# A change to a kernel

A Trainium2 kernel in Tile. Each change is traced through the code before it is run; then its result is given, and at the end why.

## The reference

~~~python
import numpy as np
def setup_inputs():
    n_experts, capacity, hidden, expert_hidden = 8, 256, 512, 2048
    return {
        "x": np.random.randn(n_experts, capacity, hidden).astype(np.float32),
        "w1": np.random.randn(n_experts, hidden, expert_hidden).astype(np.float32),
        "w2": np.random.randn(n_experts, expert_hidden, hidden).astype(np.float32),
        "b1": np.random.randn(n_experts, expert_hidden).astype(np.float32),
        "b2": np.random.randn(n_experts, hidden).astype(np.float32),
    }
def reference(x: np.ndarray, w1: np.ndarray, w2: np.ndarray,
              b1: np.ndarray, b2: np.ndarray) -> np.ndarray:
    h = np.matmul(x, w1) + b1[:, np.newaxis, :]
    h = np.maximum(h, 0)
    return (np.matmul(h, w2) + b2[:, np.newaxis, :]).astype(np.float32)
import numpy as _np_drawn
_drawn = setup_inputs
def setup_inputs():
    _np_drawn.random.seed(5911908)
    return _drawn()
~~~

## The kernel

This version passes the check below.

~~~python
from contextlib import ExitStack
import concourse.bass as bass
import concourse.tile as tile
from concourse import bass_utils, mybir
from concourse._compat import with_exitstack
@with_exitstack
def kernel_body(
    ctx: ExitStack,
    tc: tile.TileContext,
    x: bass.AP,
    w1: bass.AP,
    w2: bass.AP,
    b1: bass.AP,
    b2: bass.AP,
    out: bass.AP,
):
    nc = tc.nc
    fp32 = mybir.dt.float32
    fp16 = mybir.dt.float16
    relu = mybir.ActivationFunctionType.Relu
    PE = mybir.EngineType.PE
    E, T, H = x.shape
    M = w1.shape[2]
    P = 128
    nTB = T // P
    nKC = H // P
    nJ = M // P
    half = nJ // 2
    B = 32
    nB = P // B
    LAG = 3
    NW = 3
    NPH = 4
    GROUPS = {0: 4, 4: 2}
    HALVED = (E - 2, E - 1)
    X_LOADS = {2: 2, 4: 4}
    group_of = {first + i: (first, n) for first, n in GROUPS.items() for i in range(n)}
    def sbuf(name, shape, dtype):
        return ctx.enter_context(nc.sbuf_tensor(name, shape, dtype))
    def sem(name):
        return ctx.enter_context(nc.semaphore(name=name))
    ones1 = sbuf("ones1", [1, P], fp16)
    warm = sbuf("warm", [1, P], fp16)
    b2_sb = sbuf("b2_sb", [1, E * H], fp16)
    b1_rows = sbuf("b1_rows", [E * nB, M // nB], fp32)
    b1T = sbuf("b1T", [P, nJ * B + nB - 1], fp32)
    w1_sb = sbuf("w1_sb", [P, NW * nKC * M], fp16)
    w2_sb = sbuf("w2_sb", [P, NW * nJ * H], fp16)
    xT = sbuf("xT", [P, 2 * nKC * T], fp16)
    hT = sbuf("hT", [P, (LAG + 1) * nJ * T], fp16)
    x32 = [sbuf(f"x32_{e}", [P, nTB, H], fp32) for e in range(2)]
    x16 = {}
    for e in range(2):
        x16[e] = (sbuf(f"x_{e}", [P, nTB, H], fp16), 0, nTB)
    x_group = {}
    for first, n in X_LOADS.items():
        R = n * T // P
        x_group[first] = sbuf(f"x_{first}", [P, R, H], fp16)
        for i in range(n):
            x16[first + i] = (x_group[first], i * (P // n), R)
    results = {}
    for first, n in GROUPS.items():
        t = sbuf(f"out_{first}", [P, n * nTB, H], fp32)
        for i in range(n):
            results[first + i] = t
    results[E - 2], results[E - 1] = x32
    ph = ctx.enter_context(nc.psum_tensor("ph", [P, NPH, H], fp32))
    po = ctx.enter_context(nc.psum_tensor("po", [P, 2 * nTB * H], fp32))
    landed = {}
    def load(engine, key, **kw):
        landed[key] = sem(f"d_{key}")
        engine.dma_start(**kw).then_inc(landed[key], 16)
    s_xT = sem("xT")
    s_ph = sem("ph")
    s_credit = sem("ph_free")
    s_po = sem("po")
    s_out = [sem(f"out{tb}") for tb in range(nTB)]
    s_go = sem("weights")
    s_last = sem("last_stores")
    nc.vector.sem_inc(s_last, 16 * len(HALVED))
    def transposes(e):
        t, p0, R = x16[e]
        n = R // nTB
        if e >= 2:
            first = max(f for f in X_LOADS if f <= e)
            nc.vector.wait_ge(landed[f"x{first}"], 16)
            nc.vector.wait_ge(s_ph, nJ * (e - 1))
        mine = xT[:, e % 2 * nKC * T : (e % 2 + 1) * nKC * T].rearrange("p (kc t) -> p kc t", kc=nKC)
        last = None
        for g in range(T // R // B):
            src = t[p0 + B * g : p0 + B * (g + 1)]
            for b in range(nB):
                block = src[:, :, b * (H // nB) : (b + 1) * (H // nB)].rearrange(
                    "p (n tb) (i kc) -> p tb kc n i", tb=nTB, kc=nKC)
                dst = mine[b * B : (b + 1) * B].rearrange(
                    "p kc (tb g i n) -> p tb g kc n i", tb=nTB, i=B, n=n)
                if n == 1:
                    last = nc.vector.transpose(out=dst[:, :, g, :, 0, :], in_=block[:, :, :, 0, :])
                    continue
                for tb in range(nTB):
                    last = nc.vector.transpose(out=dst[:, tb, g], in_=block[:, tb])
        return last
    nc.vector.memset(ones1[:], 1.0)
    tc.keep_in_program_order(nc.scalar.activation(out=warm[:], in_=ones1[:], func=relu))
    tc.keep_in_program_order(nc.scalar.dma_start(
        out=b1_rows[:], in_=b1.rearrange("e (b i) -> (e b) i", b=nB)))
    for e in range(2):
        nc.sync.dma_start(out=x32[e][:], in_=x[e].rearrange("(p tb) h -> p tb h", tb=nTB))
    for e in range(2):
        nc.vector.tensor_copy(out=x16[e][0][:], in_=x32[e][:])
        if e == 0:
            transposes(e)
    for b in range(nB):
        nc.vector.transpose(
            out=b1T[b * B : (b + 1) * B, nB - 1 - b : nB - 1 - b + nJ * B],
            in_=b1_rows[:].rearrange("r (i j) -> r j i", j=nJ),
        )
    section = ctx.enter_context(ExitStack())
    by_hand = section.enter_context(tc.tile_critical(
        sync_engine=mybir.EngineType.SP, no_gpsimd_drain=True))
    def load_x(first):
        n = X_LOADS[first]
        R = n * T // P
        load(nc.gpsimd, f"x{first}", out=x_group[first][:],
             in_=x[first : first + n].rearrange("e (p r) h -> (e p) r h", r=R))
    def load_w1(e):
        if e >= NW:
            nc.gpsimd.wait_ge(s_ph, nJ * (e - NW + 1))
        at = e % NW * nKC * M
        load(nc.gpsimd, f"w1_{e}",
             out=w1_sb[:, at : at + nKC * M].rearrange("p (kc m) -> p kc m", kc=nKC),
             in_=w1[e].rearrange("(p kc) m -> p kc m", kc=nKC))
    def load_w2(e):
        if e >= NW:
            nc.gpsimd.wait_ge(s_po, nTB * (e - NW + 1))
        dst = w2_sb[:, e % NW * nJ * H : (e % NW + 1) * nJ * H].rearrange("p (j h) -> p j h", j=nJ)
        src = w2[e].rearrange("(p j) h -> p j h", j=nJ)
        size = half if e in HALVED else nJ
        for lo in range(0, nJ, size):
            load(nc.gpsimd, f"w2_{e}_{lo}", out=dst[:, lo : lo + size], in_=src[:, lo : lo + size])
    def flush(first):
        n = GROUPS[first]
        for tb in range(nTB):
            nc.gpsimd.wait_ge(s_out[tb], first + n)
        load(nc.gpsimd, f"out{first}", in_=results[first][:],
             out=out[first : first + n].rearrange("e (p r) h -> (e p) r h", r=n * nTB))
    load_w1(0)
    load(nc.gpsimd, "b2", out=b2_sb[:],
         in_=b2.rearrange("e h -> (e h)").rearrange("(o f) -> o f", o=1))
    for s in range(1, E + LAG - 1):
        if s < E:
            if s in X_LOADS:
                load_x(s)
            load_w1(s)
        if s >= LAG:
            load_w2(s - LAG)
    load_w2(E - 1)
    tc.wait_critical_data_deps()
    for first in GROUPS:
        flush(first)
    nc.vector.sem_inc(s_last, -16 * len(HALVED))
    nc.vector.sem_inc(s_xT, 1)
    def evict(e, tb):
        engine = nc.scalar if tb else nc.vector
        copy = nc.scalar.copy if tb else nc.vector.tensor_copy
        first, n = group_of.get(e, (e, 1))
        rows = P // n
        at = (e - first) * rows
        engine.wait_ge(s_po, nTB * e + tb + 1)
        for k in range(n):
            bank = (e % 2 * nTB + tb) * H
            last = copy(out=results[e][at : at + rows, k * nTB + tb, :],
                        in_=po[k * rows : (k + 1) * rows, bank : bank + H])
        last.then_inc(s_out[tb], 1)
    for s in range(E + LAG):
        if s + 1 < E:
            transposes(s + 1).then_inc(s_xT, 1)
        if s >= LAG:
            evict(s - LAG, 0)
    for s in range(E + LAG):
        if s < E:
            split = group_of.get(s, (s, 1))[1]
            if s > LAG:
                nc.scalar.wait_ge(s_po, nTB * (s - LAG))
            for j in range(nJ):
                at = (s % (LAG + 1) * nJ + j) * T
                bias_at = j * B + s * nB + nB - 1
                nc.scalar.wait_ge(s_ph, nJ * s + j + 1)
                nc.scalar.activation(
                    out=hT[:, at : at + T].rearrange("p (tb k i) -> p tb k i", tb=nTB, k=split),
                    in_=ph[:, j % NPH, 0:T].rearrange("p (tb i k) -> p tb k i", tb=nTB, k=split),
                    func=relu,
                    bias=b1T[:, bias_at : bias_at + 1],
                    scale=1.0,
                ).then_inc(s_credit, 1)
        if s >= LAG:
            evict(s - LAG, 1)
    def go(key, n=1):
        nc.sync.wait_ge(landed[key], 16)
        nc.sync.sem_inc(s_go, n)
    def store(e, p0, p1, engine):
        dst = out[e].rearrange("(p r) h -> p r h", r=nTB)
        engine.dma_start(out=dst[p0:p1], in_=results[e][p0:p1]).then_inc(s_last, 16)
    for s in range(E + LAG):
        if s == 0:
            nc.sync.wait_ge(landed["b2"], 16)
        if s < E:
            nc.sync.wait_ge(s_xT, s + 1)
            go(f"w1_{s}")
        e = s - LAG
        if e >= 2:
            for tb in range(nTB):
                nc.sync.wait_ge(s_out[tb], e - 1)
        if e >= 0 and e not in HALVED:
            go(f"w2_{e}_0", 2)
        elif e == E - 2:
            go(f"w2_{e}_0")
            go(f"w2_{e}_{half}")
        elif e == E - 1:
            go(f"w2_{e}_0")
            for tb in range(nTB):
                nc.sync.wait_ge(s_out[tb], e)
            store(E - 2, 0, P, nc.sync)
            go(f"w2_{e}_{half}")
    for tb in range(nTB):
        nc.sync.wait_ge(s_out[tb], E)
    store(E - 1, 0, P, nc.sync)
    for first in GROUPS:
        nc.sync.wait_ge(landed[f"out{first}"], 16)
    nc.tensor.sem_inc(s_credit, NPH)
    def take(s, n=1):
        nc.tensor.wait_ge(s, n).then_inc(s, -n)
    def at(value, most):
        return nc.tensor.snap(value.with_bounds(min_val=0, max_val=most))
    with nc.Fori(0, E + LAG, 1, engines=[PE]) as s:
        nc.tensor.wait_ge(s_credit, NPH)
        w_at = at(s % NW * (nKC * M), (NW - 1) * nKC * M)
        with nc.tensor.If(s < E):
            x_at = at((s & 1) * (nKC * T), nKC * T)
            take(s_go)
            with nc.Fori(w_at, w_at + nJ, half, engines=[PE]) as w_from:
                w_from = w_from.with_bounds(min_val=0, max_val=(NW - 1) * nKC * M + half)
                for j in range(half):
                    for kc in range(nKC):
                        last = nc.tensor.matmul(
                            ph[:, j % NPH, 0:T],
                            w1_sb[:, bass.ds(w_from + (kc * M + j), P, nJ)],
                            xT[:, bass.ds(x_at + kc * T, T)],
                            start=(kc == 0),
                            stop=(kc == nKC - 1),
                        )
                        if kc == 0:
                            last.wait_op(s_credit, j + 1, "sem-ge")
                    last.then_inc(s_ph, 1)
                nc.tensor.sem_inc(s_credit, -half)
        with nc.tensor.If(s >= LAG):
            b_at = at((s - LAG) * H, (E - 1) * H)
            h_at = at(((s + 1) & LAG) * (nJ * T), LAG * nJ * T)
            p_at = at(((s + 1) & 1) * (nTB * H), nTB * H)
            for lo in range(0, nJ, half):
                take(s_go)
                with nc.Fori(h_at, h_at + T, P, engines=[PE]) as h_from:
                    h_from = h_from.with_bounds(min_val=0, max_val=LAG * nJ * T + T - P)
                    o_at = at(p_at + (h_from & P) * (H // P), (2 * nTB - 1) * H)
                    bank = po[:, bass.ds(o_at, H)]
                    if lo == 0:
                        nc.tensor.matmul(bank, ones1[:], b2_sb[:, bass.ds(b_at, H)],
                                         start=True, stop=False)
                    for j in range(lo, lo + half):
                        last = nc.tensor.matmul(
                            bank,
                            hT[:, bass.ds(h_from + j * T, P)],
                            w2_sb[:, bass.ds(w_at + j * H, H)],
                            start=False,
                            stop=(j == nJ - 1),
                        )
                    if lo:
                        last.then_inc(s_po, 1)
    section.close()
    landing = nc.sync.nop().wait_op(s_last, 16 * len(HALVED), "sem-ge")
    tc.add_manual_dep(landing.ins, by_hand.name, mybir.DependencyInfo(
        mybir.DependencyClass.NoSync, mybir.DependencyReason.DATA), reason="behind the section")
_INS = ['x', 'w1', 'w2', 'b1', 'b2']
_OUTS = [((8, 256, 512), 'float32')]
def kernel(**inputs):
    import numpy as _np
    import concourse.bacc as _bacc
    import concourse.tile as _tile
    from concourse import mybir as _mybir
    from concourse.bass_utils import run_bass_kernel_spmd as _run
    nc = _bacc.Bacc("TRN2", target_bir_lowering=False, num_devices=1)
    arrays, args = {}, []
    for name in _INS:
        a = _np.ascontiguousarray(inputs[name])
        if a.dtype.kind in "iu":
            a = a.astype(_np.int64)
        arrays[f"in_{name}_dram"] = a
        args.append(nc.dram_tensor(f"in_{name}_dram", a.shape, _mybir.dt.from_np(a.dtype), kind="ExternalInput").ap())
    for i, (shape, dtype) in enumerate(_OUTS):
        dt = _mybir.dt.from_np(_np.dtype(dtype))
        args.append(nc.dram_tensor(f"out_{i}_dram", shape, dt, kind="ExternalOutput").ap())
    with _tile.TileContext(nc) as tc:
        kernel_body(tc, *args)
    r = _run(nc, [arrays], core_ids=[0])
    got = tuple(r.results[0][f"out_{i}_dram"] for i in range(len(_OUTS)))
    return got[0]
~~~

## The check

Each version is built for the chip and then run in the instruction-level simulator with its race detector on. The run must end, and the outputs must be finite and agree with the reference within bounds. A version can fail by a data race, a semaphore race, a deadlock, NaN or inf, wrong values, a read of memory that it has not written, or a refusal by the build. The simulator fills memory that was never written with NaN and refuses most reads of bytes that still belong to an earlier tile. Tile gives a tile its slot at its first write; tiles of one tag take their slots in the order in which the code first writes them, while other ready work may be reordered; a deadlock over slots is found when the kernel is built. The race detector takes semaphore waits and drains, with what follows from them, as order. Queue order serves between TensorE's matmuls and transposes, except in the row-tile case below; on another engine it does not order a compute instruction's write after an earlier compute instruction's read, whatever the distance. It also counts as data races, when nothing orders them, two engines on one PSUM bank and 32-partition quadrant, reads included; two matmuls from different row tiles of one tiling mode into one bank and quadrant; and two Pool instructions in which different Q7 cores both read or both write the same 16 partitions, the cores being counted from each operand's start partition. A wait on an engine's compute instruction covers its earlier compute instructions. Most reads of SBUF or PSUM bytes last written under another tensor's name are refused, padding included.

## Change 1, to the kernel above

~~~diff
--- before.py
+++ after.py
@@ -26,6 +26,7 @@
     nKC = H // P
     nJ = M // P
     half = nJ // 2
+    FIRST = 12
     B = 32
     nB = P // B
     LAG = 3
@@ -135,9 +136,9 @@
             nc.gpsimd.wait_ge(s_po, nTB * (e - NW + 1))
         dst = w2_sb[:, e % NW * nJ * H : (e % NW + 1) * nJ * H].rearrange("p (j h) -> p j h", j=nJ)
         src = w2[e].rearrange("(p j) h -> p j h", j=nJ)
-        size = half if e in HALVED else nJ
-        for lo in range(0, nJ, size):
-            load(nc.gpsimd, f"w2_{e}_{lo}", out=dst[:, lo : lo + size], in_=src[:, lo : lo + size])
+        cuts = (0, FIRST, nJ) if e in HALVED else (0, nJ)
+        for lo, hi in zip(cuts, cuts[1:]):
+            load(nc.gpsimd, f"w2_{e}_{lo}", out=dst[:, lo:hi], in_=src[:, lo:hi])
     def flush(first):
         n = GROUPS[first]
         for tb in range(nTB):
@@ -212,16 +213,16 @@
             for tb in range(nTB):
                 nc.sync.wait_ge(s_out[tb], e - 1)
         if e >= 0 and e not in HALVED:
-            go(f"w2_{e}_0", 2)
+            go(f"w2_{e}_0", 2 * nTB)
         elif e == E - 2:
             go(f"w2_{e}_0")
-            go(f"w2_{e}_{half}")
+            go(f"w2_{e}_{FIRST}", 2 * nTB - 1)
         elif e == E - 1:
             go(f"w2_{e}_0")
             for tb in range(nTB):
                 nc.sync.wait_ge(s_out[tb], e)
             store(E - 2, 0, P, nc.sync)
-            go(f"w2_{e}_{half}")
+            go(f"w2_{e}_{FIRST}", 2 * nTB - 1)
     for tb in range(nTB):
         nc.sync.wait_ge(s_out[tb], E)
     store(E - 1, 0, P, nc.sync)
@@ -257,25 +258,23 @@
             b_at = at((s - LAG) * H, (E - 1) * H)
             h_at = at(((s + 1) & LAG) * (nJ * T), LAG * nJ * T)
             p_at = at(((s + 1) & 1) * (nTB * H), nTB * H)
-            for lo in range(0, nJ, half):
+            with nc.Fori(h_at, h_at + T, P, engines=[PE]) as h_from:
+                h_from = h_from.with_bounds(min_val=0, max_val=LAG * nJ * T + T - P)
+                bank = po[:, bass.ds(p_at + (h_from & P) * (H // P), H)]
                 take(s_go)
-                with nc.Fori(h_at, h_at + T, P, engines=[PE]) as h_from:
-                    h_from = h_from.with_bounds(min_val=0, max_val=LAG * nJ * T + T - P)
-                    o_at = at(p_at + (h_from & P) * (H // P), (2 * nTB - 1) * H)
-                    bank = po[:, bass.ds(o_at, H)]
-                    if lo == 0:
-                        nc.tensor.matmul(bank, ones1[:], b2_sb[:, bass.ds(b_at, H)],
-                                         start=True, stop=False)
-                    for j in range(lo, lo + half):
-                        last = nc.tensor.matmul(
-                            bank,
-                            hT[:, bass.ds(h_from + j * T, P)],
-                            w2_sb[:, bass.ds(w_at + j * H, H)],
-                            start=False,
-                            stop=(j == nJ - 1),
-                        )
-                    if lo:
-                        last.then_inc(s_po, 1)
+                nc.tensor.matmul(bank, ones1[:], b2_sb[:, bass.ds(b_at, H)],
+                                 start=True, stop=False)
+                for j in range(nJ):
+                    if j == FIRST:
+                        take(s_go)
+                    last = nc.tensor.matmul(
+                        bank,
+                        hT[:, bass.ds(h_from + j * T, P)],
+                        w2_sb[:, bass.ds(w_at + j * H, H)],
+                        start=False,
+                        stop=(j == nJ - 1),
+                    )
+                last.then_inc(s_po, 1)
     section.close()
     landing = nc.sync.nop().wait_op(s_last, 16 * len(HALVED), "sem-ge")
     tc.add_manual_dep(landing.ins, by_hand.name, mybir.DependencyInfo(
~~~

### Trace

1. Hunks in order.
   - `FIRST = 12` is a new Python constant.
   - `load_w2`: the loads of experts 6 and 7 are cut at j = 12 instead of j = 8. Keys become `w2_6_0`, `w2_6_12`, `w2_7_0`, `w2_7_12`.
   - SP section: amounts added to `s_go` become 4 for a whole load, and 1 then 3 for a cut one.
   - PE section: the outer Python loop over `lo` goes. One `Fori` over the two token blocks holds a bias matmul, 16 accumulating matmuls, two `take(s_go)` and one increment of `s_po`. The address of `bank` is no longer passed through `at`.

2. Load shapes. nJ = 2048/128 = 16. `zip(cuts, cuts[1:])` with (0, 12, 16) gives (0,12) and (12,16); with (0, 16) it gives (0,16). `dst[:, lo:hi]` and `src[:, lo:hi]` have equal shapes, [128, 12, 512] and [128, 4, 512]. Together they cover all of slot e % 3. Both are cast loads from fp32 to fp16 issued on `nc.gpsimd`, the engine the Trainium skill requires for a DMA cast. Each load has its own semaphore, so no two loads in flight share a count.

3. Are all keys that SP waits on created? `go(f"w2_{e}_0")` exists for every e, and `go(f"w2_{e}_{FIRST}")` asks for `w2_6_12` and `w2_7_12`, which `load` writes into `landed`. No `w2_{e}_{half}` lookup remains. `half` itself still serves the w1 loop.

4. Token count on `s_go`. PE per w1 expert: one take. PE per w2 expert: two trips, each with one take at the top and one at `j == FIRST`, so 4. SP per w1: 1. SP per w2: `2 * nTB` = 4, or 1 + (2·2 − 1) = 4. Over the run SP adds 8 + 32 = 40, and PE removes 8 + 32 = 40. Nothing is left over and nothing is short.

5. Can a token stand for the wrong load? SP issues its waits and increments in one sequence, and PE takes in one sequence.
   - s = 0: SP adds 1 for w1_0; PE takes 1.
   - s = 3: SP adds 1 (w1_3), then 4 (w2_0); PE takes 1, then top, j = 12, top, j = 12.
   - s = 4: w1_4 adds 1 and w2_1 adds 4. If SP runs ahead, the value merely stacks. The n-th take still needs at least n tokens to have been posted, and the n-th token comes after the proper `wait_ge(landed[key], 16)`.
   - s = 9 (expert 6): the first token comes after j 0–11 landed. The next three come after `w2_6_12`. Trip 0 top uses token 1, trip 0 at j = 12 uses token 2, and trip 1 uses tokens 3 and 4.
   - s = 10 (expert 7): the same split.

   Trip 1 reads all 16 blocks only after trip 0 has consumed the token of the second load. Every increment of `s_go` is SP's and every decrement is PE's, in matching sequence, so a semaphore race finds no second producer.

6. Does the pause in the middle of an accumulation make a cycle? At s = 10, SP posts the first token, then waits `s_out[tb] >= 7`, which needs expert 6 evicted. Expert 6's `s_po` increments come from PE at s = 9, before expert 7. Its tokens were posted at SP step 9. Vector evicts tb 0 and Scalar tb 1 on `s_po >= 13` and `>= 14`. Neither needs anything of expert 7, so SP proceeds to `w2_7_12`. Pool issues all w2 loads before `flush`; `load_w2(7)` waits only for `s_po >= 10`, expert 4. No cycle appears.

7. PSUM order in the new nest. `start=True` comes once per bank, in the bias matmul, followed by 16 matmuls with `start=False`, the last with `stop`. Each trip finishes its own 2 KiB bank before the next begins. The clear by the starting matmul covers only that bank, so the other trip's sums are untouched. Formerly two groups were open at once in two banks; now one is.

8. Could PE write a bank while an evictor reads it? Trip 0 increments `s_po` before trip 1 runs, so Vector may now read tb 0 during trip 1. For even e, tb 0 is po columns 0–511 and tb 1 is 512–1023; for odd e, 1024–1535 and 1536–2047. These are different banks. The next writer of the same bank is expert e + 2, whose first token follows SP's `s_out[tb] >= e + 1` for both tb. That wait still precedes the first `go` of w2, and the bias matmul sits after the top take.

9. Who relies on the meaning of `s_po`? `load_w2(e)` waits 2(e − 2), that is both increments of expert e − 3; the last increment sits on trip 1's final matmul, after every read of that weight slot. Scalar's `s_po >= 2(s − 3)` before reuse of an hT slot means expert s − 4 is complete in both blocks. Evict waits 2e + 1 and 2e + 2, matching trip 0 and trip 1 in order. Matmuls complete in program order, per the Trainium skill, so an increment on the last covers the group.

10. The new address. `p_at` is 0 or 1024. `h_at` is a multiple of 4096, so `h_from & 128` is 0 or 128, and times 4 gives 0 or 512. The greatest start is 1536, plus 512 = 2048, exactly the width of po. Is the unsnapped expression stale? `p_at` is snapped and `h_from` is the loop's value, used unsnapped as `h_from + j * T` in the same body. Whether the builder deduces the bound of the masked term without `with_bounds` is not visible. A mask by 128 of a nonnegative value has the natural bound 128, which fits exactly.

11. Matmul operands: hT [128, 128], w2 [128, 512], both fp16, output 512 fp32 in one bank; bias contraction over one partition. Legal and unchanged. The largest `h_from` is 12416, plus 15·256 + 128 = 16384, the width of hT. The largest w2 read is 2·8192 + 15·512 + 512 = 24576, also the width.

12. Weighing. Tokens balance and keep their order, banks stay apart, and no wait lost its meaning. The riskiest new access is the read of w2 blocks 12–15 of experts 6 and 7, closed by `if j == FIRST:` with `take(s_go)` against the `go` of `w2_{e}_{FIRST}`. The remaining doubt is a refusal over the bounds of the unsnapped bank address. The version is expected to pass.

Verdict before the run: it passes the check (chance of passing: 82 in 100).

### Result

The version passed the check. It also gave the right result on a Trainium2 chip.

## Why change 1 passed

A near version failed with a data race:

~~~text
PsumBankConflict: PSUM bank conflict (core 0): PE WRITE(po) and the earlier DVE READ(po) both use PSUM bank 6, partitions 0-31, and nothing orders them: the earlier instruction is DVE instruction #116 and engine PE is only synchronized with DVE instructions through #115.
Prior Instruction I-233 : DVE TensorCopy wait:S[po]>=7 out=[dt.float32@out_0_set+393216:[[4096, 32], [1, 512]]] in=[dt.float32@po_set+1024:[[2048, 32], [1, 512]]] 
[cut]
~~~

From that version to this one:

~~~diff
--- before.py
+++ after.py
@@ -262,8 +262,9 @@
                 h_from = h_from.with_bounds(min_val=0, max_val=LAG * nJ * T + T - P)
                 bank = po[:, bass.ds(p_at + (h_from & P) * (H // P), H)]
+                take(s_go)
                 nc.tensor.matmul(bank, ones1[:], b2_sb[:, bass.ds(b_at, H)],
                                  start=True, stop=False)
                 for j in range(nJ):
-                    if j in (0, FIRST):
+                    if j == FIRST:
                         take(s_go)
                     last = nc.tensor.matmul(
~~~

The delicate place is the start of each token-block trip. The bias matmul with `start=True` is the first write of a `po` bank that expert e - 2 used, and the Vector or Scalar copy of that expert may still be reading it. What orders the two is SP: it waits `s_out[tb]` at `e - 1` before it posts expert e's first w2 `go`, and PE meets that token in `take(s_go)`. Here the take stands before the bias matmul, so the write follows the eviction.

The near version took the token only inside the `j` loop, under `if j in (0, FIRST):`, which comes after the bias matmul. Its message shows the result: a PE write of `po` against the DVE copy waiting on `S[po]>=7`, with PE synchronized with DVE only through #115 while the copy is #116. The wait value 7 is 2·3 + 0 + 1, expert 3, tb 0, at column 1024. The next writer of that bank is expert 5, whose trip 0 bias matmul is therefore the likely PE write. The deciding order comes from the code. That two engines on one bank and quadrant count as a conflict is stated in the message and the Trainium skill's PSUM page.

The trace in hindsight. The forecast was right. Step 8 decided it: it named bank reuse by expert e + 2, SP's wait on `s_out[tb]`, and "the bias matmul sits after the top take", which is the line the near version lacks. Step 12 ranked another access as riskiest, the w2 blocks 12–15; that read is closed as it says, but the near version broke at the bias matmul.

Step 4's counts recount to 40 and 40, and step 10's bounds to 2048. The doubt left open in steps 10 and 12, a refusal over the unsnapped bank address, is settled by the pass: the build accepted it.

To carry over. When a semaphore take is moved or merged around an accumulation group, check that it still precedes the group's first matmul, a bias matmul included, because that token may also carry the order after the previous reader of the PSUM bank.
